# A change to a kernel

A Trainium2 kernel in Tile. Each change is traced through the code before it is run; then its result is given, and at the end why.

## The inputs

From the reference program:

~~~python
D_MODEL = 1024
BATCH = 1
SEQ = 256
DEPTH = 1
HEAD_DIM = 64
NSA_HEADS = 8
NSA_KV_GROUPS = 2
NSA_REP = NSA_HEADS // NSA_KV_GROUPS
CMP_BLOCK = 32
CMP_STRIDE = 16
CMP_HIDDEN = 128
SLC_BLOCK = 64
SLC_TOP = 16
NSA_WINDOW = 512
NSA_QBLOCK = 64
FORCE_SCORE = 1.0e4
DIL_CONFIGS = ((128, 1), (512, 4), (2048, 16))
DIL_GROUPS = 3
DIL_HEADS_PER_GROUP = 4
DIL_HEADS = DIL_GROUPS * DIL_HEADS_PER_GROUP
DIL_QBLOCK = 128
D_FF = 2816
CONV_WIDTH = 3
RMS_EPS = 1e-6
NEG_INF = -1e30
D_IN = (NSA_HEADS * HEAD_DIM + 6 * NSA_KV_GROUPS * HEAD_DIM + 3 * NSA_HEADS
        + 3 * DIL_HEADS * HEAD_DIM + 2 * D_MODEL)
kernel_name = "hybrid_nsa_dilated_gated_merge"
_drawn_inputs = setup_inputs
def setup_inputs(seed: int = 0) -> dict:
    key = jax.random.key(seed)
    ks = jax.random.split(key, 20)
    f = jnp.float32
    dh = HEAD_DIM
    def nrm(k, shape, scale):
        return jax.random.normal(k, shape, f) * scale
    return {
        "x": jax.random.normal(ks[0], (BATCH, SEQ, D_MODEL), f),
        "g_mix": 1.0 + nrm(ks[1], (DEPTH, D_MODEL), 0.01),
        "w_in": nrm(ks[2], (DEPTH, D_MODEL, D_IN), D_MODEL ** -0.5),
        "pe_cmp_k": nrm(ks[3], (DEPTH, CMP_BLOCK, dh), 0.1),
        "w_cmp_k1": nrm(ks[4], (DEPTH, CMP_BLOCK * dh, CMP_HIDDEN), (CMP_BLOCK * dh) ** -0.5),
        "w_cmp_k2": nrm(ks[5], (DEPTH, CMP_HIDDEN, dh), CMP_HIDDEN ** -0.5),
        "pe_cmp_v": nrm(ks[6], (DEPTH, CMP_BLOCK, dh), 0.1),
        "w_cmp_v1": nrm(ks[7], (DEPTH, CMP_BLOCK * dh, CMP_HIDDEN), (CMP_BLOCK * dh) ** -0.5),
        "w_cmp_v2": nrm(ks[8], (DEPTH, CMP_HIDDEN, dh), CMP_HIDDEN ** -0.5),
        "w_proj_nsa": nrm(ks[9], (DEPTH, NSA_HEADS * dh, D_MODEL), (NSA_HEADS * dh) ** -0.5),
        "w_proj_dil": nrm(ks[10], (DEPTH, DIL_HEADS_PER_GROUP * dh, D_MODEL), (DIL_HEADS_PER_GROUP * dh) ** -0.5),
        "w_out": nrm(ks[11], (DEPTH, D_MODEL, D_MODEL), D_MODEL ** -0.5),
        "g_ffn": 1.0 + nrm(ks[12], (DEPTH, D_MODEL), 0.01),
        "w_up": nrm(ks[13], (DEPTH, D_MODEL, 2 * D_FF), D_MODEL ** -0.5),
        "conv_w": nrm(ks[14], (DEPTH, CONV_WIDTH, D_FF), CONV_WIDTH ** -0.5),
        "conv_b": nrm(ks[15], (DEPTH, D_FF), 0.01),
        "w_down": nrm(ks[16], (DEPTH, D_FF, D_MODEL), D_FF ** -0.5),
        "g_final": 1.0 + nrm(ks[17], (D_MODEL,), 0.01),
    }
def setup_inputs(seed=0):
    import zlib
    import numpy as np
    out = dict(_drawn_inputs(seed))
    spreads = {}
    factors = {'g_mix': 8.0,
     'pe_cmp_k': 8.0,
     'pe_cmp_v': 9.743,
     'g_ffn': 30.866,
     'conv_b': 41.613,
     'g_final': 33.064}
    for name, (base, spread) in spreads.items():
        noise = np.random.default_rng([zlib.crc32(name.encode()), seed]).standard_normal(out[name].shape)
        drawn = base * np.exp(spread * noise) if base else spread * noise
        out[name] = __import__('jax').numpy.asarray(drawn.astype(out[name].dtype))
    for name, factor in factors.items():
        out[name] = (out[name] * factor).astype(out[name].dtype)
    return out
~~~

## The kernel

This version passes the check below. Parts that the changes do not touch are left out, as marked.

~~~python
from contextlib import ExitStack
import numpy as np
import concourse.bass as bass
import concourse.bacc as bacc
import concourse.masks as masks
import concourse.tile as tile
from concourse import mybir
from concourse.bass_utils import run_bass_kernel_spmd
F32 = mybir.dt.float32
F32R = mybir.dt.float32r
I32 = mybir.dt.int32
AF = mybir.ActivationFunctionType
OP = mybir.AluOpType
PSUM = bass.MemoryType.PSUM
S = 256
D = 1024
DFF = 2816
NF = DFF // 256
DIN = 5656
LAG = 2
FIRST_ITEM = 9
CHUNKS = (1, 1, 1, 1, 2, 2)
HALF = 1120
SHARED = {25: 1024, 26: 1024}
ORDER = np.arange(D).reshape(8, 4, 32).transpose(1, 0, 2).reshape(-1)
QUARTERS = ((0, 0, 512), (1, 0, 512), (0, 512, 256), (1, 512, 256), (1, 768, 256), (0, 768, 256))
FIRST_SUM = 1
EPS = 1e-6
BIG = 1e30
UW = 2240
SLOPE_A = [float(s) for s in (2.0 ** (-8.0 * np.arange(1, 9) / 8)).astype(np.float32)]
SLOPE_B = [float(s) for s in (2.0 ** (-8.0 * np.arange(1, 13) / 12)).astype(np.float32)]
DIL = [((g, s), (g, s + 1)) for s in (0, 2) for g in range(3)]
INS = ["x", "g_mix", "w_in", "pe_cmp_k", "w_cmp_k1", "w_cmp_k2", "pe_cmp_v", "w_cmp_v1", "w_cmp_v2",
       "w_proj_nsa", "w_proj_dil", "w_out", "g_ffn", "w_up", "conv_w", "conv_b", "w_down", "g_final"]
def blocks(w):
    def kc(m, *rng):
        m = m.reshape(m.shape[0] // 128, 128, m.shape[1]).transpose(1, 0, 2)
        return np.concatenate([m[:, :, c0:c1] for c0, c1 in rng], axis=2)
    wi, wu, wd = w["w_in"][0], w["w_up"][0], w["w_down"][0]
    b = [kc(wi, (512, 768), (768, 896), (1024, 1152)), kc(wi, (896, 1024), (1152, 1304)), None, None]
    for i in range(2):
        b[2 + i] = kc(wi, *[(h * 64, h * 64 + 64) for h in (2 * i, 2 * i + 4, 2 * i + 1, 2 * i + 5)])
    for c in (1304, 2072):
        cols = [(c + (4 * g + s) * 64, c + (4 * g + s) * 64 + 64) for pair in DIL for g, s in pair]
        b += [kc(wi, *cols[i:i + 4]) for i in (0, 4, 8)]
    b[6:6] = [kc(w["w_cmp_v1"][0], (0, 128))]
    b[5:5] = [kc(w["w_cmp_k1"][0], (0, 128))]
    b += [kc(wi, (c, c + 256)) for c in range(2840, DIN, 256)]
    pn = w["w_proj_nsa"][0].reshape(2, 4, 64, D).transpose(1, 0, 2, 3).reshape(512, D)
    b += [kc(pn, (0, 512)), kc(w["w_proj_dil"][0], (0, D)), kc(pn, (512, 1024))]
    b += [kc(w["w_out"][0], (c, c + 256)) for c in range(0, D, 256)]
    for j in range(NF + LAG):
        if j < NF:
            b += [kc(wu, (c, c + 256)) for c in (j * 256, DFF + j * 256)]
        if j >= LAG:
            m = kc(wd[(j - LAG) * 256:(j - LAG + 1) * 256][:, ORDER], (0, D))
            b.append(np.concatenate([m[:, k, c:c + n] for k, c, n in QUARTERS], axis=1))
    return [m.reshape(128, -1) for m in b]
def small(w):
    def t(v):
        return v.reshape(-1, 128).T
    return np.concatenate([t(w["g_mix"]), t(w["g_ffn"]), t(w["conv_b"]), t(w["conv_w"]), t(w["pe_cmp_k"]),
                           t(w["pe_cmp_v"]), w["w_cmp_k2"][0], w["w_cmp_k2"][0], w["w_cmp_v2"][0]], axis=1)
def first_units(w):
    x = w["x"][0].T.reshape(8, 128, S).transpose(1, 0, 2)
    f = np.concatenate([x, blocks(w)[0].reshape(128, 8, 512)], axis=2)
    g = w["g_mix"].reshape(-1, 128).T
    out = [np.concatenate([f[:, 0, :512], g], axis=1), f[:, 0, 512:]] + [f[:, k] for k in range(1, 8)]
    return np.concatenate([c.reshape(-1) for c in out])
class Unit:
    def __init__(self, n, mm, evac=None, load=None, pre=None, o=0):
        self.n, self.mm, self.evac, self.load, self.pre, self.o = n, mm, evac, load, pre, o
        self.raw = self.hi = self.lo = None
def build(ctx, tc, a, out):
    nc = tc.nc
    V, A, P, T = nc.vector, nc.scalar, nc.gpsimd, nc.tensor
    const = ctx.enter_context(tc.tile_pool(name="const", bufs=1))
    wraw = ctx.enter_context(tc.tile_pool(name="wraw", bufs=3))
    wsp = ctx.enter_context(tc.tile_pool(name="wsp", bufs=3))
    ps = ctx.enter_context(tc.tile_pool(name="ps", bufs=2, space=PSUM))
    ctx.enter_context(tc.manual_schedule())
    def pd(shape, tag="d"):
        return ps.tile([128] + shape, F32, name="ps_" + tag, tag=tag, bufs=1 if tag == "s" else 2)
    xT = const.tile([128, 8, S], F32, name="xT")
    sm_ = const.tile([128, 328], F32, name="small")
    ident = const.tile([128, 128], F32, name="ident")
    masks.make_identity(nc, ident)
    cst = const.tile([128, 4], F32, name="cst")
# ... lines 90 to 94 left out
    def split_tiles(u):
        u.hi = wsp.tile([128, UW], F32R, name="whi", tag="hi")
        u.lo = wsp.tile([128, UW], F32R, name="wlo", tag="lo")
    def split_hi(u, c0=0, c1=None):
        c1 = c1 or u.n
        A.activation(u.hi[:, u.o + c0:u.o + c1], u.raw[:, c0:c1], AF.Copy)
    def split_lo(u, c0=0, c1=None, eng=None):
        c1 = c1 or u.n
        (eng or V).tensor_sub(u.lo[:, u.o + c0:u.o + c1], u.raw[:, c0:c1], u.hi.bitcast(F32)[:, u.o + c0:u.o + c1])
    def split_range(u, c0, c1):
        split_hi(u, c0, c1)
        split_lo(u, c0, c1)
    def hi_of(i):
        if 2 <= i < len(units):
            if units[i].load is not None or units[i] is downs[NF - 1] and units[i].hi is not None:
                return
            split_tiles(units[i])
            split_hi(units[i], 0, 1792 if units[i] in downs[FIRST_SUM:NF - 2] else None)
    def lo_of(i):
        if 2 <= i < len(units):
# ... lines 115 to 121 left out
            if i == NFIRST + 1:
                split_lo(units[i], 0, 1024)
                split_lo(units[i], 1024, 2048)
                return
            if units[i] in downs[FIRST_SUM:]:
                return
            if units[i].load is None:
                split_lo(units[i])
    def split_sums(u):
        pool = ffn["pool"]
        W = pool.tile([128, 4, 256], F32, name="W", tag="W")
        u.wh, u.wl = [pool.tile([128, 1088], F32R, name=n, tag=n, bufs=2)[:, 48:1072] for n in ("Wh", "Wl")]
        b = u.raw[:, 1024:2048].rearrange("p (a k c) -> p a k c", a=2, k=2)
        V.tensor_tensor(out=W[:, 0:2], in0=b[:, :, 0], in1=b[:, 1, None, 1].to_broadcast([128, 2, 256]), op=OP.add)
        V.tensor_tensor(out=W[:, 2], in0=W[:, 0], in1=b[:, 1, 0], op=OP.add)
        V.tensor_tensor(out=W[:, 3], in0=W[:, 2], in1=b[:, 0, 1], op=OP.add)
        f = W.rearrange("p a c -> p (a c)")
        A.activation(u.wh, f, AF.Copy)
        split_lo(u, 0, 1792)
        ffn["sums"] = lambda: V.tensor_sub(u.wl, f, u.wh.bitcast(F32))
    def load_range(u, c0, c1, q=None, dst=None):
        (q or nc.sync).dma_start(u.raw[:, c0:c1] if dst is None else dst, bass.AP(tensor=a["wts"].tensor, offset=a["wts"].offset + u.off + c0,
                                                          ap=[[u.n, 128], [1, c1 - c0]]))
    def load_unit(u):
        if u.load is not None:
            load_w1(u.load)(u)
            return
        u.raw = wraw.tile([128, UW], F32, name="raw", tag="raw")
        load_range(u, 0, u.n)
    def parts(groups, w_stationary=True, start=True, stop=True):
        banks = set()
        kick = rt.pop("kick", None)
        if kick:
            (wh, _, xh, _), po = groups[0][2][0], groups[0][1]
            l, r = (wh, xh) if w_stationary else (xh, wh)
            po = pd([64], kick) if len(kick) == 1 else po[:, :64]
            T.matmul(po, l, r[:, :64], start=True, stop=True, skip_group_check=True)
        for (bank, po, ks) in groups:
            for (wh, wl, xh, xl) in ks:
                for x in (xh, xl):
                    l, r = (wh, x) if w_stationary else (x, wh)
                    T.matmul(po, l, r, start=start and bank not in banks, stop=False, skip_group_check=True)
                    banks.add(bank)
        for (bank, po, ks) in groups:
            for n, (wh, wl, xh, xl) in enumerate(ks):
                l, r = (wl, xh) if w_stationary else (xh, wl)
                T.matmul(po, l, r, start=False, stop=stop and n == len(ks) - 1, skip_group_check=True)
    def w3(u, k):
        n = u.n // k
        return (u.hi[:, u.o:u.o + u.n].rearrange("p (k c) -> p k c", k=k),
                u.lo[:, u.o:u.o + u.n].rearrange("p (k c) -> p k c", k=k))
    hTh = const.tile([128, 8, S], F32R, name="hTh")
    hTl = const.tile([128, 8, S], F32R, name="hTl")
    tiny = const.tile([128, 16], F32, name="tiny")
    G2, CB, peT = sm_[:, 8:16], sm_[:, 16:38], sm_[:, 104:136]
    w2k, w2v = sm_[:, 136:264], sm_[:, 264:328]
    def CW(w, t):
        return sm_[:, 38 + 22 * w + t:39 + 22 * w + t]
    def split_x(kt, x, g):
        A.activation(hTh[:, kt], x, AF.Copy, scale=g[:, kt:kt + 1])
        V.scalar_tensor_tensor(hTl[:, kt], x, g[:, kt:kt + 1], hTh.bitcast(F32)[:, kt],
                               op0=OP.mult, op1=OP.subtract)
    def mean_sq(acc, tag):
        p = pd([2], tag)
        for t in range(2):
            T.matmul(p[:, t:t + 1], acc[:, t * 128:(t + 1) * 128], inv_d, start=True, stop=True)
        return p
    def rstd_of(p, name):
        rs = tiny[:, 4:6]
        A.activation(rs, p, AF.Identity, bias=epsc)
        P.tensor_tensor(out=rs, in0=rs, in1=nhalf, op=OP.pow)
        return rs
    def rows_of(rs, name, tag):
        p = pd([S], tag)
        for t in range(2):
            T.transpose(p[:, t * 128:(t + 1) * 128], rs[:, t:t + 1].to_broadcast([128, 128]), ident)
        R = const.tile([128, S], F32, name=name)
        V.tensor_copy(R, p)
        return R
    def bc(R, n):
        return R[:, None, :].to_broadcast([128, n, R.shape[-1]])
    st = ExitStack()
    att = st.enter_context(tc.tile_pool(name="att", bufs=1))
    gates = att.tile([128, 2, 24], F32, name="gates")
    qa = att.tile([128, 4, S], F32, name="qa", tag="qa")
    oah = att.tile([128, 4, S], F32R, name="oah")
    oal = att.tile([128, 4, S], F32R, name="oal")
    KH = att.tile([128, 2, 2, S], F32R, name="KH", tag="KH")
    KL = att.tile([128, 2, 2, S], F32R, name="KL", tag="KL")
    xn = [att.tile([128, D], F32, name="xn", tag=t, bufs=n) for t, n in (("E", 2), ("PT", 3))]
    scB = att.tile([128, 16], F32, name="scB")
    first = [att.tile([128, n * 768 + 8 * (t == "QS")], F32, name="first", tag=t)
             for n, t in zip(CHUNKS, ("QS", "MA", "qb", "MB0", "kb", "vb"))]
    M = {}
    def mixer_tiles():
        M["QS"] = att.tile([128, 8, S], F32R, name="QS", tag="QS")
        for n in ("qb", "kb"):
            M[n] = att.tile([128, 6, S], F32, name=n, tag=n)
        M["vb"] = att.tile([128, 2, 3, 256], F32, name="vb", tag="vb")
    Vn = att.tile([128, 2, 280], F32, name="Vn")
    OB = {}
    rt = {}
    def mmT(u, tiles, k, xh, xl, tag="d"):
        p = pd([len(tiles), S], tag)
        wh, wl = w3(u, k)
        parts([(0, p[:, i], [(wh[:, kt, c * 128:c * 128 + 128], wl[:, kt, c * 128:c * 128 + 128], xh[:, kt], xl[:, kt])
                             for kt in range(k)]) for i, c in enumerate(tiles)])
        return p
    def mm_plain(u, tag="d"):
        u.p = mmT(u, [0, 1], 8, hTh, hTl, tag)
    def mm_chunks(chunks, hooks=(), order=(0, 1, 2)):
        def f(u):
            hk = dict(hooks)
            u.p = pd([2, S])
            wh, wl = w3(u, 8)
            k0 = 0
            for n in chunks:
                for q, o in enumerate(order):
                    l, r = ((wh, hTh), (wl, hTh), (wh, hTl))[o]
                    for i in range(2):
                        for kt in range(k0, k0 + n):
                            T.matmul(u.p[:, i], l[:, kt, i * 128:i * 128 + 128], r[:, kt],
                                     start=kt == 0 and i == 0 and q == 0, stop=kt == 7 and q == 2,
                                     skip_group_check=True)
                k0 += n
                if k0 in hk:
                    hk[k0]()
        return f
    def mm_nat(u, n):
        wh, wl = w3(u, 8)
        if 2 * n <= 512:
            p = pd([2, n])
            u.p = [p[:, 0], p[:, 1]]
        else:
            p = pd([2, 512], "s")
            u.p = [p[:, 0, :n], p[:, 1, :n]]
        parts([(t if 2 * n > 512 else 0, u.p[t],
                [(wh[:, kt], wl[:, kt], hTh[:, kt, t * 128:t * 128 + 128], hTl[:, kt, t * 128:t * 128 + 128])
                 for kt in range(8)]) for t in range(2)], False)
    xr = {}
    def ev_cmp(u):
        R = rt["R"]
        t = att.tile([128, 2, 2, 128], F32, name="E", tag="E", bufs=2)
        f = att.tile([128, 4, 256], F32, name="XC", tag="MB0")
        p = u.p.rearrange("p i (s two) -> p two i s", two=2)
        Rv = R.rearrange("p (s two) -> p two s", two=2)
        for g in range(2):
            for par in range(2):
                V.tensor_tensor(out=t[par * 64:par * 64 + 64, :, g, :], in0=p[g * 64:g * 64 + 64, par],
                                in1=Rv[g * 64:g * 64 + 64, par, None, :].to_broadcast([64, 2, 128]), op=OP.mult)
        xr["t"] = t
        xr["f"] = f
    def ev_cmp2():
        t, f = xr["t"], xr["f"]
        fv = f.rearrange("p (i h) (c m) -> p h i c m", h=2, m=8)
        pv = peT.rearrange("p (i h m) -> p h i m", i=2, h=2)
        for hf in range(2):
            for i in range(2):
                V.tensor_tensor(out=fv[:, hf, i], in0=t[:, i].rearrange("p g (c m) -> p (g c) m", m=8),
                                in1=pv[:, hf, i, None, :].to_broadcast([128, 32, 8]), op=OP.add)
    def mm_first(u):
        for v in range(2):
            units[v].p = pd([2, S])
        def part(v, qs, k0, n):
            u = units[v]
            wh, wl = w3(u, 8)
            for q in qs:
                l, r = ((wh, hTh), (wh, hTl), (wl, hTh))[q]
                for i in range(2):
                    for kt in range(k0, k0 + n):
                        T.matmul(u.p[:, i], l[:, kt, i * 128:i * 128 + 128], r[:, kt],
                                 start=kt == 0 and i == 0 and q == 0, stop=kt == 7 and q == 2,
                                 skip_group_check=True)
        for k in range(8):
# ... lines 296 to 299 left out
    def ev_k(to, lo, n=2, scale=None):
        def f(u):
            dst = M[to] if isinstance(to, str) else to
            if scale is None:
                V.tensor_tensor(out=dst[:, lo:lo + n], in0=u.p, in1=bc(rt["R"], n), op=OP.mult)
            else:
                V.scalar_tensor_tensor(dst[:, lo:lo + n], u.p, scale, bc(rt["R"], n), op0=OP.mult, op1=OP.mult)
        return f
    def row_scale():
        rt["R"] = rows_of(rt["rs"], "R", "o")
    def mm_third(u):
        p = pd([2, 512], "s")
        u.p = [p[:, 0, :280], p[:, 1, :280]]
        wh, wl = w3(u, 8)
        for half in range(2):
            parts([(t, u.p[t],
                    [(wh[:, kt], wl[:, kt], hTh[:, kt, t * 128:t * 128 + 128], hTl[:, kt, t * 128:t * 128 + 128])
                     for kt in range(4 * half, 4 * half + 4)]) for t in range(2)], False,
                  start=half == 0, stop=half == 1)
    def ev_ka(u):
        k = att.tile([128, 2, S], F32, name="E", tag="E", bufs=2)
        V.tensor_tensor(out=k, in0=u.p, in1=bc(rt["R"], 2), op=OP.mult)
        xr["k"] = k
        for g in range(2):
            A.activation(KH[g * 64:g * 64 + 64, g], k[g * 64:g * 64 + 64], AF.Copy)
    def split_keys():
        k = xr["k"]
        for g in range(2):
            h = slice(g * 64, g * 64 + 64)
            A.activation(KH[64 - g * 64:128 - g * 64, g], k[h], AF.Copy)
            V.tensor_sub(KL[h, g], k[h], KH.bitcast(F32)[h, g])
    units.append(Unit(2048, lambda u: None, ev_ka))
    def mm_w1(u):
        p = rt["ph"] = pd([2, 128])
        for i in range(2):
            for m in range(16):
                j, h = m % 4, m // 8
                x = xr["f"][:, 2 * i + h].rearrange("p (c m) -> p m c", m=8)[:, m % 8, h:32]
                T.matmul(p[32 * j:32 * j + 32 - h, i], x, xr["w1"][i][m // 8][:, m % 8], start=m < 4, stop=m > 11,
                         skip_group_check=True)
    def load_w1(i):
        if i == 0:
            w = att.tile([128, 2, 8, 128], F32, name="w1k", tag="MA")
            w = [w[:, h] for h in range(2)]
        else:
            w = [att.tile([128, 8, 128], F32, name="w1v", tag="PT", bufs=3) for _ in range(2)]
        def f(u):
            for h in range(2):
                u.raw = w[h].rearrange("p m c -> p (m c)")
                load_range(u, 1024 * h, 1024 * h + 1024, dst=u.raw)
        xr.setdefault("w1", []).append(w)
        return f
    def ev_v(u):
        for t in range(2):
            A.activation(Vn[:, t, :], u.p[t], AF.Copy, scale=rt["rs"][:, t:t + 1])
    def gates_of():
        A.activation(gates, Vn[:, :, 256:280], AF.Exp, scale=-1.0)
        V.tensor_scalar(gates, gates, 1.0, None, op0=OP.add)
        V.reciprocal(gates, gates)
    units.append(Unit(2240, mm_third, ev_v))
    def q_parts(i):
        for g in range(2):
            h = slice(g * 64, g * 64 + 64)
            o = slice(64 - g * 64, 128 - g * 64)
            for j in (2 * i, 2 * i + 1):
                q, f = g * 4 + j, 1.0 / SLOPE_A[g * 4 + j]
                A.activation(M["QS"][h, q], qa[h, j], AF.Copy, scale=f)
                V.scalar_tensor_tensor(M["QS"][o, q], qa[h, j], f, M["QS"].bitcast(F32)[h, q],
                                       op0=OP.mult, op1=OP.subtract)
    def ev_qb(lo):
        def f(u):
            for i in range(2):
                V.scalar_tensor_tensor(M["qb"][:, lo + i], u.p[:, i], scB[:, lo + i:lo + i + 1], rt["R"],
                                       op0=OP.mult, op1=OP.mult)
        return f
    for i in range(2):
        units.append(Unit(2048, lambda u: mm_plain(u, "t"), ev_k(qa, 2 * i, scale=-0.125)))
    for i in range(3):
        if i:
            units.append(Unit(2048, mm_w1 if i == 2 else lambda u: None, load=i - 1))
        units.append(Unit(2048, mm_plain, ev_qb(2 * i)))
    for i in range(3):
        units.append(Unit(2048, mm_plain, ev_k("kb", 2 * i)))
    def ev_vb(i):
        def f(u):
            for t in range(2):
                A.activation(M["vb"][:, t, i, :], u.p[t], AF.Copy, scale=rt["rs"][:, t:t + 1])
        return f
    for i in range(3):
        units.append(Unit(2048, lambda u: mm_nat(u, 256), ev_vb(i), o=32))
    ML = {}
    def ml(ab, c):
        return ML[ab, c // 4][:, c % 4:c % 4 + 2]
    def ev_ml(i):
        def f(u):
            ab, c = i // 4, 2 * (i % 4)
            if c % 4 == 0:
                if ab == 0 and c == 0:
                    m = att.tile([128, 8, S], F32, name="ML0", tag="MA")
                    ML[0, 0], ML[0, 1] = m[:, :4], m[:, 4:]
                elif ab:
                    ML[1, c // 4] = att.tile([128, 4, S], F32, name="ML1", tag="MB%d" % (c // 4))
            ev_k(ML[ab, c // 4], c % 4)(u)
        return f
# ... lines 404 to 406 left out
    def mix_out(i, h, hook=None):
        if h == 0:
            mixh.append(att.tile([128, 4, S], F32R, name="mixh", tag="E", bufs=2))
            mixl.append(att.tile([128, 4, S], F32R, name="mixl", tag="PT", bufs=3))
        ho = slice(2 * h, 2 * h + 2)
        m = ml(0, 4 * i + 2 * h)
        V.tensor_tensor(out=m, in0=m, in1=ml(1, 4 * i + 2 * h), op=OP.add)
        A.activation(mixh[i][:, ho], m, AF.Copy)
        if hook:
            hook()
        V.tensor_sub(mixl[i][:, ho], m, mixh[i].bitcast(F32)[:, ho])
    def mm_pd(u):
        for h in range(4):
            p = mmT(u, [2 * h, 2 * h + 1], 2, OB['h'], OB['l'], "do"[h % 2])
            mB = ml(1, 2 * h)
            V.tensor_tensor(out=mB, in0=p, in1=mB, op=OP.mult)
            if h % 2:
                mix_out(0, h // 2)
    def mm_pn(i):
        def f(u):
            for h in range(2):
                p = mmT(u, [2 * h, 2 * h + 1], 4, oah, oal)
                m = ml(0, 4 * i + 2 * h)
                V.tensor_tensor(out=m, in0=p, in1=m, op=OP.mult)
                if i:
                    mix_out(1, h, None if h else between)
        return f
    def between():
        split_lo(units[27], 0, 1024)
        hi_of(28)
# ... lines 437 to 439 left out
    def mm_out(c):
        def f(u):
            u.p = pd([2, S], "o")
            wh, wl = w3(u, 8)
            if c:
                parts([(0, u.p[:, i], [(wh[:, kt, i * 128:i * 128 + 128], wl[:, kt, i * 128:i * 128 + 128],
                                        mixh[kt // 4][:, kt % 4], mixl[kt // 4][:, kt % 4]) for kt in range(8)])
                       for i in range(2)])
                return
            k0 = 0
            for n in (4, 2, 2):
                for q, (l, r) in enumerate(((wh, mixh), (wl, mixh), (wh, mixl)) if k0 == 6 else
                                           ((wh, mixh), (wh, mixl), (wl, mixh))):
                    for i in range(2):
                        for kt in range(k0, k0 + n):
                            T.matmul(u.p[:, i], l[:, kt, i * 128:i * 128 + 128], r[kt // 4][:, kt % 4],
                                     start=kt == 0 and i == 0 and q == 0, stop=kt == 7 and q == 2,
                                     skip_group_check=True)
                k0 += n
        return f
    def ev_out(c):
        def f(u):
            x = xT[:, 2 * c:2 * c + 2]
            V.tensor_tensor(out=x, in0=x, in1=u.p, op=OP.add)
            for k in range(2):
                split_x(2 * c + k, xT[:, 2 * c + k], G2)
            if c == 0:
                rt["sqs"] = att.tile([128, 4, 2, S], F32, name="sqs", tag="MA")
            sq = rt["sqs"][:, c]
            P.tensor_tensor(out=sq, in0=x, in1=x, op=OP.mult)
            if c:
                P.tensor_tensor(out=sq, in0=sq, in1=rt["sq"], op=OP.add)
            rt["sq"] = sq
            if c == 3:
                rt["acc2"] = const.tile([128, S], F32, name="acc2")
                P.tensor_tensor(out=rt["acc2"], in0=sq[:, 0], in1=sq[:, 1], op=OP.add)
        return f
    for c in range(4):
        units.append(Unit(2048, mm_out(c), ev_out(c)))
    ffn = {}
    def ev_u(j):
        def f(u):
            f_ = ffn["pool"]
            U = f_.tile([128, 576], F32, name="U", tag="U", bufs=2)[:, :2 * S + 4].rearrange("p (c s) -> p c s", c=2)
            V.memset(U[:, :, 0:2], 0.0)
            V.tensor_tensor(out=U[:, :, 2:], in0=u.p, in1=bc(rt["R2"], 2), op=OP.mult)
            C = f_.tile([128, 2, S], F32, name="C", tag="C", bufs=2)
            for c in range(2):
                t = 2 * j + c
                A.activation(C[:, c], U[:, c, 2:], AF.Identity, scale=CW(2, t), bias=CB[:, t:t + 1])
            ffn["C", j] = C
            if FIRST_SUM <= j - LAG:
                ffn.pop("sums")()
            for w in (1, 0):
                for c in range(2):
                    t = 2 * j + c
                    V.scalar_tensor_tensor(C[:, c], U[:, c, w:w + S], CW(w, t), C[:, c], op0=OP.mult, op1=OP.add)
        return f
    def pre_g(j):
        def f(u):
            C = ffn["C", j]
            A.activation(C, C, AF.Gelu_apprx_tanh)
        return f
    def ev_g(j):
        def f(u):
            f_ = ffn["pool"]
            M = f_.tile([128, 8, 128], F32, name="M", tag="M", bufs=2)
            V.tensor_tensor(out=M[:, 0:4].rearrange("p (c t) s -> p c (t s)", c=2), in0=u.p, in1=ffn["C", j],
                            op=OP.mult)
            n = 4
            if FIRST_SUM <= j < NF - 2:
                n = 8
                V.tensor_tensor(out=M[:, 4:6], in0=M[:, 0:4:3], in1=M[:, 1, None].to_broadcast([128, 2, 128]),
                                op=OP.subtract)
                V.tensor_tensor(out=M[:, 6], in0=M[:, 5], in1=M[:, 0], op=OP.add)
                V.tensor_sub(M[:, 7], M[:, 2], M[:, 6])
            h = f_.tile([128, 8, 128], F32R, name="ah", tag="ah", bufs=4)
            A.activation(h[:, :n], M[:, :n], AF.Copy)
            ffn["M", j] = M[:, :n], h
        return f
    def post_g(j):
        def f():
            M, h = ffn["M", j]
            n = M.shape[1]
            l = ffn["pool"].tile([128, 8, 128], F32R, name="al", tag="al", bufs=4)
            V.tensor_sub(l[:, :n], M, h.bitcast(F32)[:, :n])
            ffn["a", j] = (h, l)
        return f
    def mm_down_part(u, j, tcs, c0=0, c1=512, own=None):
        wh, wl = u.hi[:, u.o:u.o + 2048], u.lo[:, u.o:u.o + 2048]
        h, l = ffn["a", j]
        def quarter(w, kt, ch, b):
            c = (1024 + 256 * kt if b == 0 else 1792 - 256 * kt) if ch else 512 * kt + b
            return w[:, c:c + 256]
        half, seen = range(c0, c1, 256), set()
        for n, (w, x) in enumerate(((wh, h), (wh, l), (wl, h))):
            for t in sorted({t for t, _ in tcs}):
                for kt in range(2):
                    for ch in [ch for q, ch in tcs if q == t]:
                        for b in half:
                            T.matmul(ffn["y"][t][ch][:, b:b + 256] if own is None else own, x[:, 2 * kt + t],
                                     quarter(w, kt, ch, b),
                                     start=j == (0 if own is None else NF - 2) and (t, ch) not in seen,
                                     stop=j == NF - 1 and n == 2 and kt == 1, skip_group_check=True)
                            seen.add((t, ch))
    def mm_sums(u, j):
        wh, wl = [w[:, u.o + 1024:u.o + 1792].rearrange("p (b c) -> p b c", b=3) for w in (u.hi, u.lo)]
        sh, sl = [w.rearrange("p (b c) -> p b c", b=4) for w in (u.wh, u.wl)]
        h, l = ffn["a", j]
        for q, x, k in ((2, 2, 1), (1, 0, 0), (3, 7, 2), (6, 6, 6), (5, 5, 4), (7, 4, 5), (4, 3, 7)):
            yh, yl = (wh[:, k], wl[:, k]) if k < 4 else (sh[:, k - 4], sl[:, k - 4])
            for n, (w, a_) in enumerate(((yh, h), (yh, l), (yl, h))):
                T.matmul(ffn["P"][q], a_[:, x], w, start=j == FIRST_SUM and n == 0 and q in (1, 5),
                         stop=j == NF - 3 and n == 2 and q in (1, 5, 6, 7), skip_group_check=True)
    def mm_down(j):
        def f(u):
            if j == 0:
                s2 = pd([2, 512], "s")
                ta, tb = [pd([512], "t") for _ in range(2)]
                oa, ob = [pd([512], "o") for _ in range(2)]
                ffn["y"] = [[s2[:, 0], ta], [tb, s2[:, 1]]]
                ffn["P"] = dict(zip((2, 3, 1, 6, 5, 7, 4),
                                    [p[:, c:c + 256] for p in (ta, oa, ob, s2[:, 1]) for c in (0, 256)]))
            if j < FIRST_SUM:
                mm_down_part(u, j, [(t, ch) for t in range(2) for ch in range(2)])
            elif j < NF - 2:
                mm_down_part(u, j, [(0, 0), (1, 0)])
                mm_sums(u, j)
        return f
    def norm2():
        rt["rs2"] = rstd_of(mean_sq(rt["acc2"], "o"), "rs2")
    def mm_up(j, o):
        def f(u):
            if j == 0 and o == 0:
                mm_chunks((6, 2))(u)
            elif j == 0:
                mm_chunks((4, 4), [(4, norm2)], (0, 2, 1))(u)
            else:
                u.p = mmT(u, [0, 1], 8, hTh, hTl, "do"[j == 1])
        return f
    NFIRST = len(units)
    downs = [Unit(2048, mm_down(j), o=48) for j in range(NF)]
    for j in range(NF + LAG):
        if j < NF:
            units.append(Unit(2048, mm_up(j, 0), ev_u(j)))
            units.append(Unit(2048, mm_up(j, 1), ev_g(j), pre=pre_g(j)))
        if j >= LAG:
            units.append(downs[j - LAG])
    off = -2 * 128 * 2048
    for u in units:
# ... lines 590 to 592 left out
    base = att.tile([128, 256], F32, name="base")
    tab = att.tile([128, 5, 256], F32, name="tab")
    def causal(o, i):
        P.affine_select(out=o, in_=i, pattern=[[-1, 256]], compare_op=OP.is_ge, fill=BIG, base=128,
                        channel_multiplier=1)
    def tables_pool1():
        P.iota(base, pattern=[[-1, 256]], base=128, channel_multiplier=1, allow_small_or_imprecise_dtypes=True)
        causal(tab[:, 0], base)
        P.affine_select(out=tab[:, 2], in_=tab[:, 0], pattern=[[1, 256]], compare_op=OP.is_ge, fill=BIG,
                        base=0, channel_multiplier=-1)
    def tables_pool2():
        cb = att.tile([128, 2, 16], F32, name="cb")
        P.iota(cb, pattern=[[128, 2], [-16, 16]], base=-31, channel_multiplier=1, allow_small_or_imprecise_dtypes=True)
        bi = att.tile([128, 272], I32, name="bi")
        P.iota(bi[:, 0:256], pattern=[[-1, 256]], base=256, channel_multiplier=1)
        P.iota(bi[:, 256:257], pattern=[[0, 1]], base=0, channel_multiplier=1)
        tabs.update(cb=cb, bi=bi)
    def tables_pool4():
        TC = att.tile([128, 2, 4, 2, 16], F32, name="TC")
        cb, q = tabs["cb"], qa[:, 2, 0:2]
        P.tensor_tensor(out=TC[:, 0, 0, 0, 0:2], in0=q, in1=q, op=OP.mult)
        for j in range(4):
            for g in range(2):
                P.tensor_scalar(TC[:, :, j, g, :], cb, SLOPE_A[g * 4 + j], None, op0=OP.mult)
        for t in range(2):
            P.affine_select(out=TC[:, t].rearrange("p j g c -> p (j g) c"), in_=TC[:, t].rearrange("p j g c -> p (j g) c"),
                            pattern=[[0, 8], [-16, 16]], compare_op=OP.is_ge, fill=BIG, base=128 * t - 31,
                            channel_multiplier=1)
        tabs.update(TC=TC)
    def tables_dve():
        M01 = att.tile([128, 2, 16], F32, name="M01")
        V.tensor_scalar(M01, tabs["cb"], 0.0, None, op0=OP.is_ge)
        pi = att.tile([128, 512], I32, name="pi")
# ... lines 626 to 629 left out
        V.tensor_scalar(pen, pi, 0.0, BIG, op0=OP.is_gt, op1=OP.mult)
# ... lines 631 to 633 left out
        mg = att.tile([128, 2], F32, name="mg")
        pj = att.tile([128, 1], I32, name="pj")
# ... lines 636 to 639 left out
    def tables_pool3():
        causal(tab[:, 3], tab[:, 3])
        causal(tab[:, 4], tab[:, 1])
        causal(tab[:, 1], tab[:, 1])
    cmp_ = {}
    def cmp_sum():
        S2 = att.tile([128, 2, 128], F32, name="S2", tag="c1")
        A.activation(S2, rt["ph"], AF.Copy)
        cmp_["S2"] = S2
    def cmp_fold():
        cmp_["cm"] = pd([512], "o")
        p = cmp_["cm"][:, 0:64].rearrange("p (i c) -> p i c", i=2)
        for i in range(2):
            T.matmul(p[:, i], cmp_["S2"][:, i], tabs["E2"], start=True, stop=True)
    def cmp_gelu():
        w = att.tile([128, 3, 64], F32, name="gl")
        x, y, e = w[:, 0], w[:, 1], w[:, 2]
        A.activation(x, cmp_["cm"][:, 0:64], AF.Copy)
        V.scalar_tensor_tensor(y, x, 0.044715, x, op0=OP.mult, op1=OP.mult)
        V.scalar_tensor_tensor(y, y, 1.0, x, op0=OP.add, op1=OP.mult)
        V.tensor_scalar(y, y, -50.0, None, op0=OP.max)
        A.activation(e, y, AF.Exp, scale=-2.0 * float(np.sqrt(2.0 / np.pi)))
        V.tensor_scalar(e, e, 1.0, None, op0=OP.add)
        V.reciprocal(e, e)
        hk = att.tile([128, 32], F32, name="hk")
        hv = att.tile([128, 4, 32], F32, name="hv")
        V.tensor_tensor(out=hk, in0=x[:, 0:32], in1=e[:, 0:32], op=OP.mult)
        V.tensor_tensor(out=hv, in0=x[:, None, 32:64].to_broadcast([128, 4, 32]),
                        in1=e[:, None, 32:64].to_broadcast([128, 4, 32]), op=OP.mult)
        cmp_["hk"], cmp_["hv"] = hk, hv
    def cmp_kv():
        p = cmp_["cm"][:, 64:224]
        T.matmul(p[:, 0:32], w2k, cmp_["hk"], start=True, stop=True)
        T.matmul(p[:, 64:128], cmp_["hv"].rearrange("p r c -> p (r c)"), w2v, start=True, stop=True)
        cmp_["pkv"] = p
    def cmp_kv_ev():
        p = cmp_["pkv"]
        kc = cmp_["kc"]
        for g in range(2):
            V.tensor_copy(kc[g * 64:g * 64 + 64, g * 16:g * 16 + 16], p[g * 64:g * 64 + 64, g * 16:g * 16 + 16])
        vc = att.tile([128, 2, 64], F32, name="vc")
        for g in range(2):
            V.tensor_scalar(vc[:, g, :], p[:, 64:128], tabs["mg"][:, g:g + 1], None, op0=OP.mult)
        cmp_["vc"] = vc
    class Cmp:
        def send(self, tag):
            self.Er = att.tile([128, 256], F32R, name="Er", tag=tag)
            nc.sync.dma_start(self.Er.bitcast(F32), self.E.rearrange("p t h c -> p (t h c)"))
        def by_keys(self):
            p = cmp_["cm"][:, 256:512]
            for j in range(4):
                T.matmul(p[32 * j:32 * j + 32], cmp_["kc"], qa[:, j], start=True, stop=True, skip_group_check=True)
            self.sT = att.tile([128, S], F32, name="pcT", tag="pcT")
            A.activation(self.sT, p, AF.Copy)
        def qk(self):
            p = cmp_["cm"][:, 256:512]
            for t in range(2):
                T.transpose(p[:, t * 128:t * 128 + 128], self.sT[:, t * 128:t * 128 + 128], ident)
            self.p = p.rearrange("p (t j c) -> p t j c", t=2, j=4)
        def sm(self):
            E = att.tile([128, 2, 8, 16], F32, name="Ec", tag="c1")
            st_ = att.tile([128, 3, 2, 8], F32, name="cst")
            mn, dn, f = st_[:, 0], st_[:, 1], st_[:, 2]
            V.tensor_tensor(out=E, in0=self.p.rearrange("p t j (g c) -> p t (j g) c", g=2),
                            in1=tabs["TC"].rearrange("p t j g c -> p t (j g) c"), op=OP.add)
            V.tensor_reduce(out=mn, in_=E, op=OP.min, axis=mybir.AxisListType.X)
            V.tensor_tensor(out=E, in0=E, in1=mn[:, :, :, None].to_broadcast([128, 2, 8, 16]), op=OP.subtract)
            A.activation(E, E, AF.Exp, scale=-1.0)
            self.E, self.dn, self.f = E, dn, f
# ... lines 709 to 721 left out
        def tr(self):
            p = ps.tile([128, S], F32R, name="ps_o", tag="o", bufs=2)
            for t in range(2):
                T.transpose(p[:, t * 128:(t + 1) * 128], self.Er[:, t * 128:(t + 1) * 128], rt["identr"])
            self.pt = p.bitcast(F32)
        def te(self):
            pT = att.tile([128, S], F32, name="pcT", tag="pcT")
            V.tensor_copy(pT, self.pt)
            cmp_["pT"] = pT
        def pv(self):
            pass
        def fin(self):
            pass
    oA, oB = {}, {}
    class Item:
        def send(self, tag):
            r = att.tile([128, 1024], F32R, name="Er", tag=tag)
            n = self.Ef.shape[1]
            nc.sync.dma_start(r[:, :n].bitcast(F32), self.Ef)
            self.Er = r
        def turned(self, blocks):
            p = ps.tile([128, len(blocks), 128], F32R, name="ps_t", tag="t", bufs=2)
            for n, b in enumerate(blocks):
                T.transpose(p[:, n], self.Er[:, b * 128:b * 128 + 128], rt["identr"])
            return p.bitcast(F32)
    class Nsa(Item):
        def __init__(self, js, t):
            self.js, self.t, self.nk = js, t, 128 * (t + 1)
            self.n = 4 * len(js)
        def qk(self):
            js, t, nk = self.js, self.t, self.nk
            self.s = pd([2, 512], "s")
            w = 2 * nk
            for c, j in enumerate(js):
                o = [self.s[:, g, c * w:c * w + w].rearrange("p (b k) -> p b k", b=2) for g in range(2)]
                q = [M["QS"][:, g * 4 + j, t * 128:(t + 1) * 128] for g in range(2)]
                for g in range(2):
                    T.matmul(o[g], q[g], KH[:, g, :, :nk], start=c == 0, stop=False, skip_group_check=True)
                for g in range(2):
                    T.matmul(o[g], q[g], KL[:, g, :, :nk], start=False, stop=True, skip_group_check=True)
        def sm(self):
            js, t, nk, n = self.js, self.t, self.nk, self.n
            E = att.tile([128, 1024], F32, name="E", tag="E", bufs=2)
            self.Ef = E[:, :n * nk]
            self.E = self.Ef.rearrange("p (a k) -> p a k", a=n)
            st_ = att.tile([128, 24], F32, name="ast", tag="ast", bufs=2)
# ... lines 768 to 780 left out
        def sm2(self):
            js, t, n = self.js, self.t, self.n
            dn, f = self.st[:, 8:8 + n], self.st[:, 16:16 + n]
            V.tensor_scalar(dn, dn, 1e-30, None, op0=OP.max)
            V.reciprocal(dn, dn)
            for c, j in enumerate(js):
                gt = gates[:, t].rearrange("p (g j b) -> p g j b", g=2, j=4)[:, :, j, 1:3]
                V.tensor_tensor(out=f[:, 4 * c:4 * c + 4].rearrange("p (g b) -> p g b", g=2),
                                in0=dn[:, 4 * c:4 * c + 4].rearrange("p (g b) -> p g b", g=2), in1=gt, op=OP.mult)
            for i in range(n):
                V.tensor_scalar(self.E[:, i], self.E[:, i], f[:, i:i + 1], None, op0=OP.mult)
        def tr(self):
            self.sl = [(c, k, b, g) for c in range(len(self.js)) for k in range(self.nk // 128)
                       for b in range(2) for g in range(2)]
            kb = self.nk // 128
            self.pt = [self.turned([(4 * c + 2 * g + b) * kb + k for c, k, b, g in self.sl[q:q + 4]]) for q in (0, 4)]
        def te(self):
            self.PT = att.tile([128, 8, 128], F32, name="PT", tag="PT", bufs=3)
            A.activation(self.PT[:, 0:4], self.pt[0], AF.Copy)
            A.activation(self.PT[:, 4:8], self.pt[1], AF.Copy)
        def pv(self):
            js, t = self.js, self.t
            if t == 1:
                oA[js[0]] = pd([S], "o")
            for i, (c, k, b, g) in enumerate(self.sl):
                T.matmul(oA[js[c]][g * 64:g * 64 + 64, t * 128:(t + 1) * 128],
                         Vn[:, k, b * 128 + g * 64:b * 128 + g * 64 + 64], self.PT[:, i],
                         start=t == 1 and i < 2, stop=False, skip_group_check=True)
            if t == 0:
                for j in js:
# ... lines 811 to 813 left out
        def fin(self):
            if self.t == 0:
                for j in self.js:
                    A.activation(oah[:, j], oA[j], AF.Copy)
                    V.tensor_sub(oal[:, j], oA[j], oah.bitcast(F32)[:, j])
    GRP = [(0, 1, 2), (2, 0, 1)]
    dk = {}
    def dil_tiles():
        d = att.tile([128, 8 * S], F32R, name="DK", tag="QS")
        dk["kh"] = [d[:, c:c + 3 * S].rearrange("p (i k) -> p i k", i=3) for c in (48, 48 + 3 * S)]
        dk["q"] = d[:, 1600:1984].rearrange("p (i k) -> p i k", i=3)
        dk["kl"] = [att.tile([128, 4, S], F32R, name="D" + t, tag=t)[:, :3] for t in ("KH", "KL")]
        for up, kl in enumerate(dk["kl"]):
            P.memset(kl.bitcast(F32)[64 - up * 64:128 - up * 64], 0.0)
    class Dil(Item):
        def __init__(self, ss, t):
            self.ss, self.t, self.nk = ss, t, 128 * (t + 1)
        def split(self):
            if self.t == 0:
                return
            up, i = self.ss[0] % 2, 3 * (self.ss[0] // 2)
            h, o = slice(up * 64, up * 64 + 64), slice(64 - up * 64, 128 - up * 64)
            self.q, self.kh, self.kl = dk["q"], dk["kh"][up], dk["kl"][up]
            q, k = M["qb"][h, i:i + 3, 128:256], M["kb"][h, i:i + 3]
            A.activation(self.q[h], q, AF.Copy)
            A.activation(self.kh[h], k, AF.Copy)
            A.activation(self.kh[o], k, AF.Copy)
            V.tensor_sub(self.q[o], q, self.q.bitcast(F32)[h])
            V.tensor_sub(self.kl[h], k, self.kh.bitcast(F32)[h])
        def qk(self):
            ss, t, nk = self.ss, self.t, self.nk
            pf = pd([2, 512], "s").rearrange("p b c -> p (b c)")
            self.ps = [pf[:, b:b + 3 * nk].rearrange("p (g k) -> p g k", g=3)
                       for b in [(s % 2) * (256 if t else 512) for s in ss]]
            todo = []
            for c, s in enumerate(ss):
# ... lines 850 to 867 left out
        def sm(self):
            ss, t, nk = self.ss, self.t, self.nk
            E = att.tile([128, 1024], F32, name="E", tag="E", bufs=2)
            self.Ef = E[:, :3 * len(ss) * nk]
            self.E = self.Ef.rearrange("p (c g k) -> p c g k", c=len(ss), g=3)
            st_ = att.tile([128, 24], F32, name="ast", tag="ast", bufs=2)
            self.dn = st_[:, 8:8 + len(ss)]
            for c, s in enumerate(ss):
                mn = st_[:, c:c + 1]
                V.tensor_tensor_reduce(out=self.E[:, c], in0=self.ps[c], in1=tab[:, 2 - s % 2:5 - s % 2, 256 - nk:256],
                                       scale=SLOPE_B[s], scalar=3e38, op0=OP.add, op1=OP.min, accum_out=mn)
                A.activation(self.E[:, c], self.E[:, c], AF.Exp, bias=mn, scale=-1.0, accum_out=self.dn[:, c:c + 1])
        def sm2(self):
            dn = self.dn
            V.tensor_scalar(dn, dn, 1e-30, None, op0=OP.max)
            V.reciprocal(dn, dn)
            for c in range(len(self.ss)):
                V.tensor_scalar(self.E[:, c], self.E[:, c], dn[:, c:c + 1], None, op0=OP.mult)
        def tr(self):
            self.sl = [(c, k, q) for k in range(self.nk // 128) for q in range(3) for c in range(len(self.ss))]
            kb = self.nk // 128
            self.pt = [self.turned([(3 * c + q) * kb + k for c, k, q in self.sl[i:i + 4]]) for i in (0, 4)]
        def te(self):
            self.PT = att.tile([128, 8, 128], F32, name="PT", tag="PT", bufs=3)
            A.activation(self.PT[:, 0:4], self.pt[0], AF.Copy)
            V.tensor_copy(self.PT[:, 4:6], self.pt[1][:, :2])
        def pv(self):
# ... lines 895 to 911 left out
        def fin(self):
            if self.t == 0:
                j = self.ss[0] // 2
                A.activation(OB['h'][:, j], oB[j], AF.Copy)
                V.tensor_sub(OB['l'][:, j], oB[j], OB['h'].bitcast(F32)[:, j])
    LA = 5
    loaded = 3
    u0, u1 = units[0], units[1]
    def load_to(n):
        nonlocal loaded
        while loaded < min(n, len(units)):
            load_unit(units[loaded])
            loaded += 1
# ... lines 925 to 927 left out
    def load_first(t, c0, n, q=nc.sync):
        nonlocal off
        q.dma_start(t[:, c0:c0 + n], bass.AP(tensor=a["first"].tensor, offset=a["first"].offset + off,
                                             ap=[[n, 128], [1, n]]))
        off += 128 * n
# ... lines 933 to 938 left out
    u2.raw = wraw.tile([128, UW], F32, name="raw", tag="raw")
# ... lines 940 to 949 left out
    kc0 = att.tile([128, 32], F32, name="kc0")
    V.memset(kc0, 0.0)
    cmp_["kc"] = kc0
    E2 = att.tile([128, 32], F32, name="E2")
    V.tensor_reduce(out=E2, in_=ident.rearrange("p (j c) -> p c j", j=4), op=OP.add, axis=mybir.AxisListType.X)
# ... lines 955 to 963 left out
    for n, f in zip(CHUNKS, first):
        for c in range(0, 768 * n, 768):
# ... lines 966 to 971 left out
            if k == 0:
                V.tensor_scalar(hTh[:, 0], x, g[:, 0:1], None, op0=OP.mult)
                V.scalar_tensor_tensor(hTl[:, 0], x, g[:, 0:1], hTh.bitcast(F32)[:, 0], op0=OP.mult, op1=OP.subtract)
            else:
                if k < 3:
                    V.tensor_copy(h[0], r[0])
                split_x(k, x, g)
            for v in range(2):
                if k not in (1, 2) or v:
                    A.activation(h[v], r[v], AF.Copy)
                V.tensor_sub(l[v], r[v], h32[v])
            k += 1
# ... lines 984 to 987 left out
        A.activation(xn[t], xn[t], AF.Square, scale=1.0 / 32, accum_out=ms[:, t:t + 1])
    rt["rs"] = tiny[:, 2:4]
    A.activation(ms, ms, AF.Identity, bias=epsc)
    P.tensor_tensor(out=rt["rs"], in0=ms, in1=nhalf, op=OP.pow)
# ... lines 992 to 1001 left out
    def at(i):
        return items.get(i, [])
    def turn(j):
        for t in range(2):
            V.transpose(Y[:, t].rearrange("p (j k r) -> p j k r", j=4, k=8)[:, j],
                        xT[:, :, t * 128 + 32 * j:t * 128 + 32 * j + 32])
    def spread(j):
        for b in range(4):
            nc.sync.dma_start(X[32 * j:32 * j + 32, :, b * 256:b * 256 + 256],
                              Y[32 * b:32 * b + 32, :, j * 256:j * 256 + 256])
    post = []
    for i, u in enumerate(units):
        if i == FIRST_ITEM:
            rt["identr"] = att.tile([128, 128], F32R, name="identr")
            A.activation(rt["identr"], ident, AF.Copy)
        if i == 9:
            cmp_sum()
# ... lines 1019 to 1029 left out
        for it in at(i - 1):
            it.sm()
        if i > 2 and i != 6:
            lo_of(i + 1)
        if i == 10:
# ... lines 1035 to 1037 left out
        for it in at(i - 1):
            it.send("MA" if isinstance(it, Cmp) else {20: "KH", 21: "KL"}.get(i, "MB%d" % (i % 2)))
        if u in downs[3:7]:
            spread(downs.index(u) - 3)
# ... lines 1042 to 1050 left out
        if i == 14:
            ob = att.tile([128, 4, S], F32R, name="ob", tag="qa")
# ... lines 1053 to 1057 left out
        if i == NFIRST:
            st.close()
            ffn["pool"] = ctx.enter_context(tc.tile_pool(name="ffn", bufs=1))
            gf = ffn["pool"].tile([128, D], F32, name="gf")
            nc.scalar.dma_start(gf, bass.AP(tensor=a["g_final"].tensor, offset=a["g_final"].offset,
                                            ap=[[0, 128], [1, D]]))
            X = ffn["pool"].tile([128, 2, D], F32, name="X")
            sq = ffn["pool"].tile([128, 512], F32, name="sq")
            Y = ffn["pool"].tile([128, 2, D], F32, name="Y")
# ... lines 1067 to 1071 left out
        if i == 2:
            split_tiles(units[3])
            for c in (0, 1024):
                split_hi(units[3], c, c + 1024)
        if not 24 <= i <= 26 and i > 1 and i != 3:
            hi_of(i + 2)
        if i == 5:
            lo_of(7)
        if units[min(i + 2, len(units) - 1)] in downs[FIRST_SUM:NF - 2]:
            split_sums(units[i + 2])
        if units[min(i + 2, len(units) - 1)] is downs[NF - 2]:
            split_lo(units[i + 2])
        if i == 2:
# ... lines 1085 to 1128 left out
    def add(xs, y, t):
        V.scalar_tensor_tensor(xs, y, rt["rs2"][:, t:t + 1], xs, op0=OP.mult, op1=OP.add)
# ... lines 1131 to 1148 left out
        (V if t or ch else P).tensor_tensor(out=Y[:, t, ch * 512 + c0:ch * 512 + c1], in0=xs,
                                      in1=gf[:, ch * 512 + c0:ch * 512 + c1], op=OP.mult)
    def store(t, k):
        Z = ffn["pool"].tile([128, D], F32, name="Z", tag="M", bufs=2)
        o, r, z = out[0, t * 128:(t + 1) * 128], rs3[:, t:t + 1], Z.rearrange("p (k b c) -> p b k c", k=8, b=4)
        y = Y[:, t].rearrange("p (b k c) -> p b k c", k=8, b=4)
        c = 128 * k
        if k < 8:
            V.tensor_scalar(z[:, :, k:], y[:, :, k:], r, None, op0=OP.mult)
            nc.sync.dma_start(o[:, c:], Z[:, c:])
        A.activation(z[:, :, :k], y[:, :, :k], AF.Copy, scale=r)
        (nc.scalar if t else nc.sync).dma_start(o[:, :c], Z[:, :c])
    p, q = ffn["P"], ffn["pool"].tile([128, 4, 256], F32, name="Q", tag="W")
# ... lines 1162 to 1178 left out
def kernel(**inputs):
# ... lines 1180 to 1188 left out
    for name, v in laid.items():
        arrays[f"in_{name}_dram"] = v
        aps[name] = nc.dram_tensor(f"in_{name}_dram", v.shape, mybir.dt.from_np(v.dtype), kind="ExternalInput").ap()
    out = nc.dram_tensor("out_0_dram", (1, S, D), F32, kind="ExternalOutput").ap()
# ... lines 1193 to 1197 left out
~~~

## The check

Each version is built for the chip and then run in the instruction-level simulator with its race detector on. The run must end, and the outputs must be finite and agree with the reference within bounds. A version can fail by a data race, a semaphore race, a deadlock, NaN or inf, wrong values, a read of memory that it has not written, or a refusal by the build. The simulator fills memory that was never written with NaN and refuses most reads of bytes that still belong to an earlier tile. Tile gives a tile its slot at its first write; tiles of one tag take their slots in the order in which the code first writes them, while other ready work may be reordered; a deadlock over slots is found when the kernel is built. The race detector takes semaphore waits and drains, with what follows from them, as order. Queue order serves between TensorE's matmuls and transposes, except in the row-tile case below; on another engine it does not order a compute instruction's write after an earlier compute instruction's read, whatever the distance. It also counts as data races, when nothing orders them, two engines on one PSUM bank and 32-partition quadrant, reads included; two matmuls from different row tiles of one tiling mode into one bank and quadrant; and two Pool instructions in which different Q7 cores both read or both write the same 16 partitions, the cores being counted from each operand's start partition. A wait on an engine's compute instruction covers its earlier compute instructions. Most reads of SBUF or PSUM bytes last written under another tensor's name are refused, padding included.

## Change 1, to the kernel above

~~~diff
--- before.py
+++ after.py
@@ -24,7 +24,7 @@
 SHARED = {25: 1024, 26: 1024}
 ORDER = np.arange(D).reshape(8, 4, 32).transpose(1, 0, 2).reshape(-1)
 QUARTERS = ((0, 0, 512), (1, 0, 512), (0, 512, 256), (1, 512, 256), (1, 768, 256), (0, 768, 256))
-FIRST_SUM = 1
+FIRST_SUM = 0
 EPS = 1e-6
 BIG = 1e30
 UW = 2240
@@ -494,6 +494,8 @@
                 for c in range(2):
                     t = 2 * j + c
                     V.scalar_tensor_tensor(C[:, c], U[:, c, w:w + S], CW(w, t), C[:, c], op0=OP.mult, op1=OP.add)
+            if j == LAG:
+                ffn.pop("late")()
         return f
     def pre_g(j):
         def f(u):
@@ -506,16 +508,23 @@
             M = f_.tile([128, 8, 128], F32, name="M", tag="M", bufs=2)
             V.tensor_tensor(out=M[:, 0:4].rearrange("p (c t) s -> p c (t s)", c=2), in0=u.p, in1=ffn["C", j],
                             op=OP.mult)
-            n = 4
-            if FIRST_SUM <= j < NF - 2:
-                n = 8
+            h = f_.tile([128, 8, 128], F32R, name="ah", tag="ah", bufs=4)
+            def sums():
                 V.tensor_tensor(out=M[:, 4:6], in0=M[:, 0:4:3], in1=M[:, 1, None].to_broadcast([128, 2, 128]),
                                 op=OP.subtract)
                 V.tensor_tensor(out=M[:, 6], in0=M[:, 5], in1=M[:, 0], op=OP.add)
                 V.tensor_sub(M[:, 7], M[:, 2], M[:, 6])
-            h = f_.tile([128, 8, 128], F32R, name="ah", tag="ah", bufs=4)
+            n = 8 if 0 < j < NF - 2 else 4
+            if n == 8:
+                sums()
             A.activation(h[:, :n], M[:, :n], AF.Copy)
             ffn["M", j] = M[:, :n], h
+            if j == 0:
+                def late():
+                    sums()
+                    A.activation(h[:, 4:], M[:, 4:], AF.Copy)
+                    V.tensor_sub(ffn["a", 0][1][:, 4:], M[:, 4:], h.bitcast(F32)[:, 4:])
+                ffn["late"] = late
         return f
     def post_g(j):
         def f():
@@ -549,7 +558,7 @@
         for q, x, k in ((2, 2, 1), (1, 0, 0), (3, 7, 2), (6, 6, 6), (5, 5, 4), (7, 4, 5), (4, 3, 7)):
             yh, yl = (wh[:, k], wl[:, k]) if k < 4 else (sh[:, k - 4], sl[:, k - 4])
             for n, (w, a_) in enumerate(((yh, h), (yh, l), (yl, h))):
-                T.matmul(ffn["P"][q], a_[:, x], w, start=j == FIRST_SUM and n == 0 and q in (1, 5),
+                T.matmul(ffn["P"][q], a_[:, x], w, start=j == 0 and n == 0 and q in (1, 2, 4, 5),
                          stop=j == NF - 3 and n == 2 and q in (1, 5, 6, 7), skip_group_check=True)
     def mm_down(j):
         def f(u):
~~~

### Trace

1. The hunks, in order.
- `FIRST_SUM = 0`: moves the slices `downs[FIRST_SUM:NF - 2]`, `downs[FIRST_SUM:]`, the `ffn.pop("sums")` condition and the branch in `mm_down`. Touches tags hi, lo, W, Wh, Wl.
- `ev_u`: at `j == LAG` it calls `ffn.pop("late")()`.
- `ev_g`: the three sum instructions become `sums()`; `h` is allocated before them; n is 8 for 0 < j < 9, else 4. For j = 0 a closure `late` writes M[:, 4:8], h[:, 4:8] and the al tile [:, 4:8].
- `mm_sums`: start at j == 0, n == 0, for q in (1, 2, 4, 5). Touches the s, t and o banks.

2. Unit positions with N = NFIRST: u0 N, g0 N+1, u1 N+2, g1 N+3, u2 N+4, g2 N+5, d0 N+6, u3 N+7, g3 N+8, d1 N+9. Does each `ffn.pop("sums")` find an entry? `split_sums(units[i + 2])` now runs first at i = N+4 for d0, with u2 as unit i. Formerly it first ran at i = N+7 for d1, with u3 as unit i. The pop for d0 is in ev_u(2), for d1 in ev_u(3): the same offset. Pops occur for j = 2..10, nine of them; `downs[0:9]` has nine members. The last pair is ev_u(10) with d8. The counts match, and the passing pair u3/d1 shows that the pop follows the set at this offset.

3. Weights of d0. `hi_of(N+6)` at i = N+4 writes hi columns 0..1791 (plus 48). `split_sums` writes lo 0..1791 and builds W from raw 1024..2047. `lo_of` returns for `downs[FIRST_SUM:]`, so lo is not written twice by that line. Does anything read hi or lo 1792..2047 of d0? `mm_down(0)` takes the branch `j < NF - 2`: `mm_down_part` with ch = 0 reads 512*kt + b, at most column 1023, and `mm_sums` reads 1024..1791. Block 3 is never read directly; it enters through raw in W. Closed.

4. Slot order for lo (bufs=3): lo of N+5 is written by `lo_of(i + 1)` early in iteration N+4, before `split_sums` writes lo of N+6. The order follows unit order, and the slot taken is that of N+3, whose matmul is in an earlier iteration. W has one slot: W of d0 is read last by the `sums` lambda in ev_u(2), and W of d1 is first written at i = N+7. The pool sizes do not grow, since every tag existed with the same shape.

5. `late`: does M of j = 0 still own its slot? Tag M has bufs=2. ev_g(0) takes one slot, ev_g(1) the other, and ev_g(2) needs one of the two again. `late` is called in ev_u(2), unit N+4, ahead of ev_g(2), unit N+5. M2's first write therefore waits for instructions already issued. `late` on V writes M4, M5, M6, M7 from M0..M3, all written by ev_g(0). ACT then writes h[:, 4:], and V subtracts with h's bytes under h's own name. These cross-engine edges are tracked by tile accesses. The closure keeps j = 0's M and h, because they are locals of that call.

6. Does `ffn["a", 0]` exist when `late` runs? It is set by `post_g(0)`. The lines that drain `post` are left out. g0 is unit N+1 and `late` belongs to N+4, three units later; d0's matmul at N+6 needs the same key. The printed lines give no reason for the drain to be that late. The al tile is [128, 8, 128] with bufs=4, so [:, 4:] is in bounds and l of j = 0 still owns its slot.

7. Who reads h[:, 4:] and l[:, 4:] of j = 0? `mm_sums(u, 0)` with x = 7, 6, 5, 4, from d0 at N+6. Is ev_u(2) issued before d0's matmul? `ffn["sums"]` writes u.wl in the same evacuation, and the passing d1 reads its u.wl after ev_u(3) at the same distance. `late` ends that same function, so its writes precede the reads. All 8 blocks are written: 0..3 by ev_g and post_g, 4..7 by `late`.

8. For other j: n = 8 for j = 1..8 and 4 for 9, 10, as before. `mm_down_part` uses x = 2*kt+t ≤ 3. Closed.

9. PSUM banks. ta holds P2 (lo) and P3 (hi); oa P1, P6; ob P5, P7; s2[:, 1] holds P4 (lo), and its hi half belongs to y[1][1]. s2[:, 0] and tb are y[0][0] and y[1][0]. At j = 0 `mm_down_part` starts s2[:, 0] and tb once each through `seen`. The sum order is q = 2, 1, 3, 6, 5, 7, 4. q = 2 starts ta and clears its bits; q = 3 later overwrites the hi half, whose bits are clear, then adds. q = 1 starts oa before 6; q = 5 starts ob before 7; q = 4 starts s2[:, 1]. The Trainium skill's page on PSUM says that a start clears bits over the whole 2 KiB bank and not data, so a start after its sibling would lose sums. Here each start precedes its sibling, and at j = 1 none recurs.

10. The hi half of s2[:, 1]: formerly j = 0 wrote it directly. Now no sum writes it. Is it read unwritten? Its bits are cleared by q = 4's start, so a matmul of j = 9 or 10 into y[1][1] without start overwrites it, which is right since no direct partial exists. `mm_down_part` takes `own`, which redirects one quarter with start at NF-2. If the left-out tail sends (1, 1) hi to `own` and still reads s2[:, 1] hi, that read meets bytes not written under this name. The calls are left out; this remains a risk, not a finding.

11. Arithmetic: are the direct j = 0 partials now missing anywhere? Blocks are B11, B21, B22, B12. W0 = B11+B12, W1 = B22+B12, W2 = W0+B22, W3 = W2+B21; M4 = A11-A21, M5 = A22-A21, M6 = M5+A11, M7 = A12-M6. This is the seven-product form, where P2, P3 and P4 each belong to one output quarter. The tail combines P after j = 8 linearly, so moving j = 0 from direct partials into products gives the same sums. Rounding grows by one more of eleven terms.

12. Tag o: oa and ob are now first written at N+6 instead of N+9. Earlier o tiles are mm_up(1)'s at N+2 and N+3, read by ev_u(1) and ev_g(1). Those readers do not depend on d0's matmuls, so the wait for the slots ends. N+7 and N+8 use "d". No cycle. New operands: V and ACT work on SBUF F32/F32R as before; PE writes stay in one bank each, 256 columns, on all rows of the array, so no row tiles mix.

13. Weighing. No printed line fails. The riskiest new access is PE's read of h and l blocks 4..7 of j = 0, closed by `ffn.pop("late")()` in ev_u(2), beside the pop that supplies u.wl. The remaining doubt is the tail's use of the hi half of s2[:, 1], with the drain of `post` behind it. The forecast is a pass.

Verdict before the run: it passes the check (chance of passing: 80 in 100).

### Result

The version passed the check. It also gave the right result on a Trainium2 chip.

## Why change 1 passed

A near version read memory that it had not written, or went out of bounds:

~~~text
RuntimeError: Attempt to read data for psum tensor ps_t_3064 (id: 91) accessed memory that's potentially conflicting with
  - ps_t_2108 (line 743, 
~~~

From that version to this one:

~~~diff
--- before.py
+++ after.py
@@ -495,4 +495,6 @@
                     t = 2 * j + c
                     V.scalar_tensor_tensor(C[:, c], U[:, c, w:w + S], CW(w, t), C[:, c], op0=OP.mult, op1=OP.add)
+            if j == LAG:
+                ffn.pop("late")()
         return f
     def pre_g(j):
@@ -507,14 +509,21 @@
             V.tensor_tensor(out=M[:, 0:4].rearrange("p (c t) s -> p c (t s)", c=2), in0=u.p, in1=ffn["C", j],
                             op=OP.mult)
-            n = 4
-            if FIRST_SUM <= j < NF - 2:
-                n = 8
+            h = f_.tile([128, 8, 128], F32R, name="ah", tag="ah", bufs=4)
+            def sums():
                 V.tensor_tensor(out=M[:, 4:6], in0=M[:, 0:4:3], in1=M[:, 1, None].to_broadcast([128, 2, 128]),
                                 op=OP.subtract)
                 V.tensor_tensor(out=M[:, 6], in0=M[:, 5], in1=M[:, 0], op=OP.add)
                 V.tensor_sub(M[:, 7], M[:, 2], M[:, 6])
-            h = f_.tile([128, 8, 128], F32R, name="ah", tag="ah", bufs=4)
+            n = 8 if 0 < j < NF - 2 else 4
+            if n == 8:
+                sums()
             A.activation(h[:, :n], M[:, :n], AF.Copy)
             ffn["M", j] = M[:, :n], h
+            if j == 0:
+                def late():
+                    sums()
+                    A.activation(h[:, 4:], M[:, 4:], AF.Copy)
+                    V.tensor_sub(ffn["a", 0][1][:, 4:], M[:, 4:], h.bitcast(F32)[:, 4:])
+                ffn["late"] = late
         return f
     def post_g(j):
@@ -550,5 +559,5 @@
             yh, yl = (wh[:, k], wl[:, k]) if k < 4 else (sh[:, k - 4], sl[:, k - 4])
             for n, (w, a_) in enumerate(((yh, h), (yh, l), (yl, h))):
-                T.matmul(ffn["P"][q], a_[:, x], w, start=j == FIRST_SUM and n == 0 and q in (1, 5),
+                T.matmul(ffn["P"][q], a_[:, x], w, start=j == 0 and n == 0 and q in (1, 2, 4, 5),
                          stop=j == NF - 3 and n == 2 and q in (1, 5, 6, 7), skip_group_check=True)
     def mm_down(j):
~~~

The start flags of `mm_sums` are the weak point. With `FIRST_SUM = 0`, `downs[0]` no longer sends all four (t, ch) pairs through `mm_down_part`, only `[(0, 0), (1, 0)]`. Those start the banks `s2[:, 0]` and `tb`. The banks `ta` and `s2[:, 1]` now get their first matmul from `mm_sums`: q = 2 in `ta`, q = 4 in `s2[:, 1]`. The line `start=j == 0 and n == 0 and q in (1, 2, 4, 5)` starts all four sum banks, each before any other product in it (q = 3 after 2, 6 after 1, 7 after 5).

The near version kept `q in (1, 5)`, so q = 2 had no start. By the Trainium skill's PSUM page, such a matmul adds wherever an earlier matmul left the bit set. It therefore takes in the bytes of an older tile of tag "t". The message reports a read through `ps_t_3064` of bytes conflicting with `ps_t_2108`; the message names no variable, but of the changes between the two versions only the start flags touch PSUM, and in tag "t" they touch only `ta`. The same lack in `s2[:, 1]` is read from the code, not run.

With `FIRST_SUM = 1`, the j = 0 call over all four pairs protected both banks through `start=j == (0 if own is None else NF - 2)`. The `late` hunks only delay the sums for j = 0. The near version computed them inside `ev_g`, with n = 8.

The trace in hindsight. The forecast was right. Step 9 decided it: it lists the starts of `ta`, `oa`, `ob` and `s2[:, 1]` and finds each ahead of its sibling, the very thing the near version lacked. Recounted: nine pops for nine members of `downs[0:9]`, seven products in four banks, at most column 1023 of d0 read by `mm_down_part`, `oa` and `ob` first written at N+6. Step 6 rested on the left-out drain of `post`, step 2 on an evacuation order that the printed lines show only by the pair u3/d1, and step 10 left the tail's use of the upper half of `s2[:, 1]` open. The passing run settles these for this version. Step 9 did not say what a missing start would do in `ta`.

To carry over. When a change moves the first matmul of an accumulation to other code, list each PSUM bank with the instruction that now writes it first. Check that this one has start set and that no later start in the bank follows a sibling's partial sum in the same 32-partition quadrants.
